# A change to a kernel

A Trainium2 kernel in raw Bass. Each change is traced through the code before it is run; then its result is given, and at the end why.

## The inputs

From the reference program:

~~~python
D_MODEL = 1024
BATCH = 1
SEQ = 1024
DEPTH = 1
DEC_BATCH = 8
DEC_SEQ = 4
PAST_LEN = 4096
PAGE_SIZE = 128
HEAD_DIM = 64
N_GROUPS = 3
HEADS_PER_GROUP = 4
N_HEADS = N_GROUPS * HEADS_PER_GROUP
D_ATT = N_HEADS * HEAD_DIM
D_ATT_OUT = HEADS_PER_GROUP * HEAD_DIM
WINDOWS = (128, 512, 2048)
DILATIONS = (1, 4, 16)
C_CONV = D_MODEL
CONV_WIDTH = 31
D_FF = -(-8 * D_MODEL // (3 * 256)) * 256
N_IN = 3 * D_ATT + 2 * C_CONV + 2 * D_MODEL
RMS_EPS = 1e-6
LN_EPS = 1e-5
NEG_INF = -1e30
ATT_SCALE = HEAD_DIM ** -0.5
kernel_name = "dilated_window_conformer_conv_gated_hybrid_step"
_drawn_inputs = setup_inputs
def setup_inputs(seed: int = 0) -> dict:
    key = jax.random.key(seed)
    ks = jax.random.split(key, 24)
    f32 = jnp.float32
    nrm = lambda k, shape, scale: jax.random.normal(k, shape, f32) * scale
    lens = [min(w, PAST_LEN) for w in WINDOWS]
    return {
        "x_prompt": nrm(ks[0], (BATCH, SEQ, D_MODEL), 1.0),
        "x_sample": nrm(ks[1], (DEC_BATCH, DEC_SEQ, D_MODEL), 1.0),
        "cache_kv_w128": nrm(ks[2], (DEPTH, DEC_BATCH, lens[0], 2, HEADS_PER_GROUP, HEAD_DIM), 1.0),
        "cache_kv_w512": nrm(ks[3], (DEPTH, DEC_BATCH, lens[1], 2, HEADS_PER_GROUP, HEAD_DIM), 1.0),
        "cache_kv_w2048": nrm(ks[4], (DEPTH, DEC_BATCH, lens[2], 2, HEADS_PER_GROUP, HEAD_DIM), 1.0),
        "state_conv": nrm(ks[5], (DEPTH, DEC_BATCH, CONV_WIDTH - 1, C_CONV), 0.5),
        "norm_mix_w": 1.0 + nrm(ks[6], (DEPTH, D_MODEL), 0.02),
        "w_in": nrm(ks[7], (DEPTH, D_MODEL, N_IN), D_MODEL ** -0.5),
        "q_norm_w": 1.0 + nrm(ks[8], (DEPTH, HEAD_DIM), 0.02),
        "k_norm_w": 1.0 + nrm(ks[9], (DEPTH, HEAD_DIM), 0.02),
        "w_att": nrm(ks[10], (DEPTH, D_ATT_OUT, D_MODEL), D_ATT_OUT ** -0.5),
        "conv_w": nrm(ks[11], (DEPTH, CONV_WIDTH, C_CONV), CONV_WIDTH ** -0.5),
        "conv_b": nrm(ks[12], (DEPTH, C_CONV), 0.02),
        "conv_ln_w": 1.0 + nrm(ks[13], (DEPTH, C_CONV), 0.02),
        "conv_ln_b": nrm(ks[14], (DEPTH, C_CONV), 0.02),
        "w_conv_out": nrm(ks[15], (DEPTH, C_CONV, D_MODEL), C_CONV ** -0.5),
        "w_out": nrm(ks[16], (DEPTH, D_MODEL, D_MODEL), D_MODEL ** -0.5),
        "norm_ffn_w": 1.0 + nrm(ks[17], (DEPTH, D_MODEL), 0.02),
        "w_gate_up": nrm(ks[18], (DEPTH, D_MODEL, 2 * D_FF), D_MODEL ** -0.5),
        "w_down": nrm(ks[19], (DEPTH, D_FF, D_MODEL), D_FF ** -0.5),
    }
def setup_inputs(seed=0):
    import zlib
    import numpy as np
    out = dict(_drawn_inputs(seed))
    spreads = {}
    factors = {'q_norm_w': 8.0,
     'k_norm_w': 3.685,
     'conv_b': 4.033,
     'conv_ln_w': 6.61,
     'conv_ln_b': 8.0,
     'norm_ffn_w': 4.034}
    for name, (base, spread) in spreads.items():
        noise = np.random.default_rng([zlib.crc32(name.encode()), seed]).standard_normal(out[name].shape)
        drawn = base * np.exp(spread * noise) if base else spread * noise
        out[name] = __import__('jax').numpy.asarray(drawn.astype(out[name].dtype))
    for name, factor in factors.items():
        out[name] = (out[name] * factor).astype(out[name].dtype)
    return out
~~~

## The kernel

This version passes the check below. Parts that the changes do not touch are left out, as marked.

~~~python
from contextlib import ExitStack
import concourse.bass as bass
from concourse import mybir
F32 = mybir.dt.float32
F32R = mybir.dt.float32r
ALU = mybir.AluOpType
ACT = mybir.ActivationFunctionType
AX_X = mybir.AxisListType.X
ds = bass.ds
P = 128
D = 1024
SEQ = 1024
DEC_B, DEC_S = 8, 4
NS = DEC_B * DEC_S
T = SEQ + NS
NCH = 3
CH = T // NCH
PC2 = SEQ - 2 * CH
KT = D // P
HD = 64
NG, NH = 3, 4
GW = NH * HD
DATT = NG * GW
WIN = (128, 512, 2048)
DIL = (1, 4, 16)
CW = 31
HIST = CW - 1
SEG = HIST + DEC_S
ULEN = HIST + SEQ + DEC_B * SEG
DFF = 2816
FT = DFF // P
SCALE = HD ** -0.5
RMS_EPS, LN_EPS = 1e-6, 1e-5
NEG = -1e30
OFF_Q = 0
OFF_UA = 3 * DATT
OFF_UB = OFF_UA + D
OFF_GA = OFF_UB + D
OFF_GB = OFF_GA + D
# ... lines 40 to 46 left out
NIT = FT // 2
NJOBS = FFN0 + 6 * NIT
# ... lines 49 to 52 left out
FREED_BY_ACT = KT
TAPS_GLU = 13
TAPS_QKV = 9
V_B, V_LW, V_LB, V_NF = CW, CW + 1, CW + 2, CW + 3
NVEC = CW + 4
SW = 256 + 8
def build(nc, a):
# ... lines 60 to 62 left out
    def at(name, shape, dt, offset):
        return nc.alloc_sbuf_tensor_at(name, shape, dt, offset=offset)
    def perm(name, shape, dt=F32):
        n = 4
        for s in shape[1:]:
            n *= s
        t = at(name, shape, dt, cursor[0])
        cursor[0] += (n + 31) // 32 * 32
        return t
    ident = perm("ident", [P, P])
# ... lines 73 to 76 left out
    smask = perm("smask", [P, NG, 2 * P])
    vec = perm("vec", [P, KT, NVEC])
    qkw = perm("qkw", [P, 2])
# ... lines 80 to 86 left out
    REG = KT * T * 4
    S1, S2, S3, S4, S5 = (R0 + i * REG for i in range(5))
    xhi = at("xhi", [P, KT, T], F32R, S1)
    xlo = at("xlo", [P, KT, T], F32R, S2)
    conv = at("conv", [P, KT, T], F32, S3)
    misc = S4
    zt = [at(f"zt{i}", [P, T], F32, misc + i * T * 4) for i in range(2)]
    sg = at("sg", [P, T], F32, misc + 2 * T * 4)
    sqb = at("sqb", [P, T], F32, misc + 3 * T * 4)
    rsb = at("rsb", [P, T], F32, misc + 4 * T * 4)
    U0 = misc + 5 * T * 4
    u = at("u", [P, KT, ULEN], F32, U0)
    utail = at("utail", [P, KT, NS], F32, misc + 2 * T * 4)
    urow = at("urow", [HIST, D], F32, U0 + KT * ULEN * 4 + 4096)
    urows = at("urows", [NS, D], F32, U0 + KT * ULEN * 4 + 8192)
    sprod = at("sprod", [P, DEC_B, DEC_S, CW], F32, U0 + KT * ULEN * 4)
    xtok = at("xtok", [P, KT + 1, D], F32, S3)
    wb = at("wb", [P, D], F32, S3 + 9 * D * 4)
    vrow = at("vrow", [P, D], F32, S3 + 10 * D * 4)
    srow = at("srow", [P, 2, D], F32, S3 + 11 * D * 4)
    assert S3 + 13 * D * 4 <= U0
    junk = at("junk", [P, D], F32, U0 + KT * ULEN * 4)
    qk = at("qk", [P, NG, 4, T], F32, S1)
    vt = [at(f"vt{i}", [P, 2, T], F32, S1 + (12 + 2 * i) * T * 4) for i in range(2)]
    othi = at("othi", [P, 2, T], F32R, S1 + 12 * T * 4)
    otlo = at("otlo", [P, 2, T], F32R, S1 + 14 * T * 4)
    o12 = at("o12", [P, 2, KT, SW], F32, S1)
    cur2 = [S4]
    def reg(name, shape, dt=F32):
        n = 4
        for x in shape[1:]:
            n *= x
        t = at(name, shape, dt, cur2[0])
        cur2[0] += (n + 31) // 32 * 32
        return t
# ... lines 122 to 159 left out
    aclo = [at(f"aclo{i}", [P, 2, T], F32R, S4 + (4 + 2 * i) * T * 4) for i in range(2)]
    sil = [at(f"sil{i}", [P, T], F32, S5 + i * T * 4) for i in range(2)]
    ytok = [at(f"ytok{i}", [P, D], F32, S5 + i * D * 4) for i in range(4)]
    ps = ctx.enter_context(nc.psum_tensor("ps", [P, 8, 512], F32))
    def sem(name):
        return ctx.enter_context(nc.semaphore(name))
    s_const = sem("s_const")
    s_ut, s_urow = sem("s_ut"), sem("s_urow")
    s_x = [sem(f"s_x{t}") for t in range(KT + 1)]
    s_ss, s_rs, s_xs, s_tr, s_ahi, s_alo = (sem(n) for n in ("s_ss", "s_rs", "s_xs", "s_tr", "s_ahi", "s_alo"))
    s_vt, s_vec, s_stt, s_stu, s_pad = (sem(n) for n in ("s_vt", "s_vec", "s_stt", "s_stu", "s_pad"))
    s_raw = [sem(f"s_raw{i}") for i in range(2)]
    s_hi, s_lo, s_pe = sem("s_hi"), sem("s_lo"), sem("s_pe")
    s_z = [sem(f"s_z{i}") for i in range(2)]
    s_zfd = [sem(f"s_zfd{i}") for i in range(2)]
    s_zfa = [sem(f"s_zfa{i}") for i in range(2)]
    s_sig, s_conv = sem("s_sig"), sem("s_conv")
# ... lines 177 to 190 left out
        sem(n) for n in ("s_prod", "s_sc", "s_row", "s_rowT", "s_rowt", "s_snew", "s_prow", "s_pexp", "s_ppT", "s_ptr", "s_pv", "s_kcf"))
# ... lines 192 to 197 left out
        sem(n) for n in ("s_xT", "s_xte", "s_x1c", "s_sqj", "s_sqs", "s_r2", "s_r2s", "s_n", "s_nhi", "s_nlo"))
# ... lines 199 to 202 left out
    def job_use(n):
        if n < ATT0:
            return n
        if n < CO0:
            return Z_ATT0 + 4 * (n - ATT0) + 3
        if n < FFN0 + 4:
            return Z_CO0 + n - CO0
        if n >= NJOBS - 2:
            return Z_FFN0 + 12 * NIT - (8 if n == NJOBS - 2 else 4) + 3
        k, i = (n - FFN0 - 4) % 6, (n - FFN0 - 4) // 6
        return Z_FFN0 + 4 + 12 * i + (0, 1, 2, 3, 7, 11)[k]
    def finished(eng, n):
        use = job_use(n)
        eng.wait_ge(s_z[use % 2], NCH * (use // 2 + 1))
    ATT_BLOCKS = [(g, b) for g in range(NG) for b in range(KT)]
    NB = len(ATT_BLOCKS)
    def two_key_blocks(g, b):
        return (g == 0 and b > 0) or (g == 1 and b % 2 == 1)
    KV_MOVES = []
# ... lines 222 to 224 left out
    MOVES = [(g, mv) for g in range(NG) for mv in KV_MOVES[g] + [("s", 0), ("s", 1)]]
    w_in = a["w_in"][0]
    scr_z = a["scr_z"]
    def win_cols(c0):
        return w_in[:, ds(c0, P)].rearrange("(k p) f -> p k f", p=P)
    scr_q, scr_o = a["scr_q"], a["scr_o"]
    NOUT_C = 1 + DEC_B + 1 + 4 + 16 + NG * DEC_B
    NCACHE = 2 * DEC_B + 4 * DEC_B + 1
    def tile_cols(w, c0):
        return w[0][:, ds(c0, P)].rearrange("(k p) f -> p k f", p=P)
    def att_half(h):
        return a["w_att"][0][:, h * 512:(h + 1) * 512].rearrange("(k p) f -> p k f", p=P)
    def down_half(i, h):
        return a["w_down"][0][ds(i * (2 * P), 2 * P), h * 512:(h + 1) * 512].rearrange("(k p) f -> p k f", p=P)
    def z(s, c):
        return ps[:, 3 * s + c, 0:CH]
    def cols(c):
        return slice(c * CH, (c + 1) * CH)
    def permuted(g, dst, src, c):
        d = DIL[g]
        n = CH if c < 2 else PC2
        if d == 1:
            return [(dst[:, cols(c)], src)]
        to = dst[:, 0:SEQ].rearrange("p (r i) -> p i r", r=d)[:, c * CH // d:(c * CH + n) // d, :]
        pairs = [(to, src[:, 0:n].rearrange("p (i r) -> p i r", r=d))]
        if c == 2:
            pairs.append((dst[:, SEQ:T], src[:, PC2:CH]))
        return pairs
    block = ctx.enter_context(nc.Block())
    @block.sync
    def _(sp):
        def load(slot, src, wait_lo=None):
            if wait_lo is not None:
                sp.wait_ge(s_lo, wait_lo)
            k = src.shape[1]
            sp.dma_start(raw[slot][:, :].rearrange("p (k f) -> p k f", k=k), src).then_inc(s_raw[slot], 16)
        for t in range(KT):
            sp.dma_start(xtok[:, t, :], a["x_prompt"][0, t * P:(t + 1) * P, :]).then_inc(s_x[t], 16)
            if t == 0:
                sp.dma_start(wb[:, :], a["norm_mix_w"].partition_broadcast(P).rearrange("q a d -> q (a d)")).then_inc(s_const, 16)
                sp.dma_start(ident[:, :], a["c_ident"]).then_inc(s_const, 16)
        sp.dma_start(xtok[0:NS, KT, :], a["x_sample"].rearrange("b s d -> (b s) d")).then_inc(s_x[KT], 16)
        sp.dma_start(vrow[0:CW, :], a["conv_w"][0]).then_inc(s_const, 16)
        for i, n in enumerate(("conv_b", "conv_ln_w", "conv_ln_b", "norm_ffn_w")):
            sp.dma_start(vrow[CW + i:CW + i + 1, :], a[n]).then_inc(s_const, 16)
        for h in range(2):
            sp.dma_start(srow[0:4 * HIST, h, :], a["state_conv"][0, 4 * h:4 * h + 4].rearrange("b r c -> (b r) c")).then_inc(s_const, 16)
        for t_, n_ in ((headmean, "c_headmean"), (allmean, "c_allmean"), (band, "c_band"), (pair, "c_pair")):
            sp.dma_start(t_[:, :], a[n_]).then_inc(s_const, 16)
        sp.dma_start(smask[:, :, :], a["c_smask"]).then_inc(s_const, 16)
        load(0, win_cols(OFF_UA))
        load(1, win_cols(OFF_UB))
        with nc.allow_non_contiguous_dma(reason="128 weights"):
            for i, n in enumerate(("q_norm_w", "k_norm_w")):
                for h in range(2):
                    sp.dma_start(qkw[HD * h:HD * h + HD, i:i + 1], a[n].rearrange("a d -> d a")).then_inc(s_const, 16)
        with sp.Fori(1, KT) as j:
            load(0, win_cols(j * P + OFF_UA), 2 * j - 1)
            load(1, win_cols(j * P + OFF_UB), 2 * j)
        def store(m):
            n = m - QKV0
            if n < 6 * NG:
                sp.wait_ge(s_ztd, NCH * (n + 1))
            else:
                sp.wait_ge(s_zta, NCH * (n - 6 * NG + 1))
            sp.dma_start(scr_z[n], zt[m % 2][:, :]).then_inc(s_zst[m % 2], 16)
# ... lines 291 to 306 left out
        for i in range(2):
            sp.wait_ge(s_zst[i], 16 * (ATT0 - QKV0) // 2)
            sp.wait_ge(s_z[i], NCH * (ATT0 // 2))
        def load_v(g):
            if g == 2:
                sp.wait_ge(s_vfree, 1)
            sp.dma_start(vt[g % 2][:, :, :], scr_z[6 * g + 4:6 * g + 6].rearrange("n p t -> p n t")).then_inc(s_vin[g % 2], 16)
# ... lines 314 to 316 left out
        sp.wait_ge(s_urow, 1)
        sp.dma_start(a["conv_prompt"][0, 0], urow[0:HIST, :]).then_inc(s_out, 16)
        sp.wait_ge(s_urow, 2)
        for b in range(DEC_B):
            sp.dma_start(a["conv_sample"][0, b, HIST - DEC_S:HIST, :], urows[DEC_S * b:DEC_S * b + DEC_S, :]).then_inc(s_out, 16)
        for g in range(NG):
            n = len(KV_MOVES[g]) + 2
# ... lines 324 to 333 left out
            else:
                for r in range(16):
                    sp.dma_start(out[r:SEQ:16, :], rows[HD * (r % 2):HD * (r % 2) + HD, r // 2, :]).then_inc(s_out, 16)
            for b in range(DEC_B):
                sp.dma_start(a[f"kv_sample{g}"][0, b, WIN[g] - DEC_S:WIN[g]].rearrange("t k h d -> t (k h d)"),
# ... lines 339 to 363 left out
        def cache_tile(n, kind, g, b):
            c = a[("cache_kv_w128", "cache_kv_w512", "cache_kv_w2048")[g]][0, b, :, kind].rearrange("t h d -> t (h d)")
            if n >= 4:
                if n - 4 < NG * DEC_B:
                    sp.wait_ge(s_prod, n - 4 + 1)
                else:
                    sp.wait_ge(s_kcf, n - 4 - NG * DEC_B + 1)
            if g == 0:
                sp.dma_start(kc[n % 4][:, 0, :], c).then_inc(s_kc[n % 4], 16)
            else:
                sp.dma_start(kc[n % 4][:, :, :], c.rearrange("(i r) d -> i r d", r=DIL[g])[:, 0:DEC_S, :]).then_inc(s_kc[n % 4], 16)
# ... lines 375 to 383 left out
        def gate_load(n):
            if n >= 2:
                if n - 2 < KT:
                    sp.wait_ge(s_zfd[(n - 2) % 2], NCH * (GATE0 // 2 + (n - 2) // 2 + 1))
                else:
                    sp.wait_ge(s_zfd[(n - 2) % 2], NCH * (GATE0 // 2 + (n - 2) // 2 + 1))
            else:
                sp.wait_ge(s_oTl, 6)
            src = 6 * NG + (2 * n if n < KT else 2 * (n - KT) + 1)
            sp.dma_start(sgs[n % 2][:, :], scr_z[src]).then_inc(s_sgs[n % 2], 16)
        def xj_load(j):
            if j >= 2:
                sp.wait_ge(s_xT, 3 * (j - 1))
            sp.dma_start(xj[j % 2][:, 0:KT, :], a["x_prompt"][0, :, j * P:(j + 1) * P].rearrange("(t p) f -> p t f", p=P)).then_inc(s_xj[j % 2], 16)
            sp.dma_start(xj[j % 2][0:NS, KT, :], a["x_sample"].rearrange("b s d -> (b s) d")[:, j * P:(j + 1) * P]).then_inc(s_xj[j % 2], 16)
# ... lines 399 to 426 left out
        for t in range(KT + 1):
# ... lines 428 to 430 left out
            dst = a["y_prompt"][0, t * P:(t + 1) * P, :] if t < KT else a["y_sample"].rearrange("b s d -> (b s) d")
            sp.dma_start(dst, ytok[t % 4][0:n, :]).then_inc(s_yst[t % 4], 16)
        for i in range(4):
            sp.wait_ge(s_yst[i], 16 * ((KT + 1 + 3 - i) // 4))
# ... lines 435 to 437 left out
    def _(pool):
        for g, name in enumerate(("cache_kv_w128", "cache_kv_w512", "cache_kv_w2048")):
            keep = WIN[g] - DEC_S
            for b in range(DEC_B):
                src = a[name][0, b, DEC_S:WIN[g]].rearrange("t k h d -> t (k h d)")
                dst = a[f"kv_sample{g}"][0, b, 0:keep].rearrange("t k h d -> t (k h d)")
                if g == 2:
                    for q in range(4):
                        pool.wait_ge(s_lo, FFN0 + 1 + (4 * b + q) * 2)
                        r = slice(q * keep // 4, (q + 1) * keep // 4)
                        pool.dma_start(dst[r, :], src[r, :]).then_inc(s_cache, 16)
                else:
                    pool.wait_ge(s_lo, (4 if g else 2) * b + 3)
                    pool.dma_start(dst, src).then_inc(s_cache, 16)
        pool.dma_start(a["conv_sample"][0, :, 0:HIST - DEC_S, :], a["state_conv"][0, :, DEC_S:HIST, :]).then_inc(s_cache, 16)
    NC0 = 2 + 5 + 2 + 1 + 4 + 4
    @block.tensor
    def _(pe):
        def split_products(out, w, k, rhs_hi, rhs_lo, first, last):
            wh, wl = w
            pe_mm = nc.tensor.matmul
            pe_mm(out, wh, rhs_hi, start=first, stop=False)
            pe_mm(out, wh, rhs_lo, start=False, stop=False)
            return pe_mm(out, wl, rhs_hi, start=False, stop=last)
        def wk(slot, k):
            return (whi[slot][:, k * P:(k + 1) * P], wlo[slot][:, k * P:(k + 1) * P])
        pe.wait_ge(s_const, 16 * NC0)
        for t in range(KT + 1):
            n = P if t < KT else NS
            pe.wait_ge(s_xs, t + 1)
            for h in range(2):
                grp = 2 * t + h
                if grp >= 4:
                    pe.wait_ge(s_alo, grp - 3)
                for k in range(4):
                    mm = nc.tensor.transpose(ps[:, grp % 4, k * n:(k + 1) * n],
                                             xtok[0:n, t, (4 * h + k) * P:(4 * h + k + 1) * P], ident[0:n, 0:n])
                mm.then_inc(s_tr, 1)
        for k in range(KT):
            mm = nc.tensor.transpose(ps[:, 4, k * NVEC:(k + 1) * NVEC], vrow[0:NVEC, k * P:(k + 1) * P], ident[0:NVEC, 0:NVEC])
        mm.then_inc(s_vt, 1)
        hn = 4 * HIST
        for k in range(KT):
            if k >= 2:
                pe.wait_ge(s_stu, k - 1)
            for h in range(2):
                mm = nc.tensor.transpose(ps[:, 5 + k % 2, h * hn:(h + 1) * hn], srow[0:hn, h, k * P:(k + 1) * P], ident[0:hn, 0:hn])
            mm.then_inc(s_stt, 1)
        def tile_job(slot, n, rhs_hi, rhs_lo, free=None, after=None):
            pe.wait_ge(s_lo, n + 1)
            for c in range(NCH):
                if free:
                    pe.wait_ge(free[0][slot], free[1] + c)
                for k in range(KT):
                    mm = split_products(z(slot, c), wk(slot, k), k, rhs_hi[:, k, cols(c)], rhs_lo[:, k, cols(c)], k == 0, k == KT - 1)
                mm.then_inc(s_z[slot], 1)
                if after:
                    after(c)
        pe.wait_ge(s_alo, 2 * (KT + 1))
        pe.wait_ge(s_stu, KT)
        for s in range(2):
            tile_job(s, s, xhi, xlo)
        with pe.Fori(1, KT) as j:
            for s in range(2):
                tile_job(s, 2 * j + s, xhi, xlo, (s_zfd, NCH * j - (NCH - 1)))
        with pe.Fori(0, NG) as g:
            for i in range(6):
                def mean_squares(c, i=i):
                    q = NCH * (i - 1) + c
                    pe.wait_ge(s_sq, 12 * g + (q + 1))
                    if q >= 2:
                        pe.wait_ge(s_sqrt, 12 * g + (q - 1))
                    nc.tensor.matmul(ps[:, 6 + q % 2, 0:CH], headmean[:, :], sqb[:, cols(c)], start=True, stop=True).then_inc(s_ssr, 1)
                tile_job(i % 2, 6 * g + (QKV0 + i), xhi, xlo, (s_zfd, 3 * NCH * g + (NCH * (QKV0 // 2 + i // 2 - 1) + 1)),
                         after=mean_squares if 1 <= i <= 4 else None)
# ... lines 513 to 540 left out
        for n, (g, mv) in enumerate(MOVES):
# ... lines 542 to 561 left out
            if mv == ("s", 1):
                nc.tensor.drain().then_inc(s_vfree, 1)
        def scores(n):
            g, b = ATT_BLOCKS[n]
            if n >= 2:
                pe.wait_ge(s_max, n - 1)
            w = 2 * P if two_key_blocks(g, b) else P
            k0 = (b + 1) * P - w
            for h in range(NH):
                r = slice(HD * (h % 2), HD * (h % 2) + HD)
                mm = nc.tensor.matmul(ps[:, 2 * (n % 2) + h % 2, (h // 2) * 256:(h // 2) * 256 + w], qk[r, g, h // 2, b * P:(b + 1) * P],
                                      qk[r, g, 2 + h // 2, k0:k0 + w], start=True, stop=True)
            mm.then_inc(s_S, 1)
        def turn_probs(n):
            g, b = ATT_BLOCKS[n]
            pe.wait_ge(s_P, n + 1)
            if n >= 1:
                pe.wait_ge(s_pta, n)
                pe.wait_ge(s_ptd, n)
            two = two_key_blocks(g, b)
            for x in range(2 if two else 1):
                for h in range(NH):
                    to = ps[:, 4 + x, h * P:(h + 1) * P] if two else ps[:, 4 + h // 2, (h % 2) * P:(h % 2 + 1) * P]
                    mm = nc.tensor.transpose(to, pb[:, n % 2, h, x * P:(x + 1) * P], ident[:, :])
            mm.then_inc(s_PT, 1)
        def weighted_sums(n):
            g, b = ATT_BLOCKS[n]
            pe.wait_ge(s_pta, n + 1)
            pe.wait_ge(s_ptd, n + 1)
            if n >= 2:
                pe.wait_ge(s_Oe, n - 1)
            nk = 2 if two_key_blocks(g, b) else 1
            for h in range(NH):
                for x in range(nk):
                    mm = nc.tensor.matmul(ps[:, 6 + n % 2, h * HD:(h + 1) * HD], pt[:, n % 2, x * NH + h, :],
                                          kv[:, g, b + 1 - nk + x, 1, h * HD:(h + 1) * HD], start=x == 0, stop=x == nk - 1)
            mm.then_inc(s_O, 1)
# ... lines 599 to 664 left out
        def turn_x(j, c):
            r = 3 * j + c
            if r >= 2:
                pe.wait_ge(s_xte, r - 1)
            if c == 0:
                pe.wait_ge(s_xj[j % 2], 32 * (j // 2 + 1))
            for x in range(4 if c < 2 else 1):
                n = P if c < 2 else NS
                mm = nc.tensor.transpose(ps[:, 6 + r % 2, x * P:x * P + n], xj[j % 2][0:n, 4 * c + x, :], ident[0:n, 0:n])
            mm.then_inc(s_xT, 1)
# ... lines 675 to 681 left out
        for c in range(NCH):
            if c == 2:
                pe.wait_ge(s_r2s, 1)
            nc.tensor.matmul(ps[:, 6 + c % 2, 0:CH], allmean[:, :], sqs[:, cols(c)], start=True, stop=True).then_inc(s_r2, 1)
        def down(i, n, zn, b, half):
            pe.wait_ge(s_lo, n + 1)
            for j in range(4):
                s = j % 2
                for c in range(NCH):
                    pe.wait_ge(s_zfd[s], NCH * zn + (NCH * (j // 2 - FREED_BY_ACT - 1) + c + 1))
                    for k in range(2):
                        w0 = k * 512 + j * P
                        mm = split_products(z(s, c), (whi[half][:, w0:w0 + P], wlo[half][:, w0:w0 + P]), k,
                                            achi[b][:, k, cols(c)], aclo[b][:, k, cols(c)], k == 0, k == 1)
                    mm.then_inc(s_z[s], 1)
        pe.wait_ge(s_nlo, KT)
        for t in range(4):
# ... lines 699 to 720 left out
    def _(act):
        def split_hi(slot, n, z2, first=False):
            act.wait_ge(s_raw[slot], 16 * z2 + 16)
            if isinstance(n, int) and n >= 2:
                finished(act, n - 2)
            elif not first:
                act.wait_ge(s_z[slot], NCH * z2)
            nc.scalar.copy(whi[slot][:, :], raw[slot][:, :]).then_inc(s_hi, 1)
        act.wait_ge(s_pad, 1)
        def stats(t):
            n = P if t < KT else NS
            act.wait_ge(s_x[t], 16)
            act.activation(junk[0:n, :], xtok[0:n, t, :], ACT.Square, accum_out=ss[0:n, t:t + 1])
            act.drain()
            act.activation(rs9[0:n, t:t + 1], ss[0:n, t:t + 1], ACT.Sqrt, bias=eps[0:n, 0:1], scale=1.0 / D).then_inc(s_rs, 1)
        def evac(t):
            n = P if t < KT else NS
            for h in range(2):
                act.wait_ge(s_tr, 2 * t + h + 1)
                act.copy(xhi[:, 4 * h:4 * h + 4, t * P:t * P + n],
                         ps[:, (2 * t + h) % 4, 0:4 * n].rearrange("p (k n) -> p k n", k=4)).then_inc(s_ahi, 1)
        for t in range(KT + 2):
            if t <= KT:
                stats(t)
            if t == 1:
                split_hi(0, 0, 0, first=True)
                split_hi(1, 1, 0, first=True)
            if t >= 1:
                evac(t - 1)
        def glu_sigmoid(j, first=False):
            split_hi(0, 2 * j + 2, j + 1)
            for c in range(NCH):
                act.wait_ge(s_z[1], NCH * j + (c + 1))
                if not first:
                    act.wait_ge(s_zfd[0], NCH * j + (c + 1 - NCH))
                act.activation(sg[:, cols(c)], z(1, c), ACT.Sigmoid).then_inc(s_sig, 1)
            split_hi(1, 2 * j + 3, j + 1)
        glu_sigmoid(0, first=True)
        with act.Fori(1, KT) as j:
            glu_sigmoid(j)
        for g in range(NG):
            for i in range(6):
                m = QKV0 + 6 * g + i
                s = m % 2
                for c in range(NCH):
                    if 1 <= i <= 4:
                        q = 12 * g + NCH * (i - 1) + c
                        act.wait_ge(s_ssr, q + 1)
                        if i > 1:
                            act.wait_ge(s_ztd, NCH * (m - 2 - QKV0) + c + 1)
                        act.activation(rsb[:, cols(c)], ps[:, 6 + q % 2, 0:CH], ACT.Sqrt, bias=eps[:, 0:1]).then_inc(s_sqrt, 1)
                    act.wait_ge(s_z[s], NCH * (m // 2) + c + 1)
                    if i < 4:
                        act.activation(sqb[:, cols(c)], z(s, c), ACT.Square).then_inc(s_sq, 1)
                split_hi(s, m + 2, m // 2 + 1)
        for j in range(KT):
            for s in range(2):
                m = GATE0 + 2 * j + s
                split_hi(s, m + 2, m // 2 + 1)
                for c in range(NCH):
                    act.wait_ge(s_z[s], NCH * (m // 2) + c + 1)
                    act.wait_ge(s_zst[s], 16 * ((m - QKV0) // 2))
                    act.activation(zt[s][:, cols(c)], z(s, c), ACT.Sigmoid).then_inc(s_zta, 1)
                    act.drain().then_inc(s_zfa[s], 1)
        act.wait_ge(s_ut, 1)
        act.copy(urow[:, :].rearrange("p (a b) -> p a b", a=2), ps[0:HIST, 0:2, :]).then_inc(s_urow, 1)
        act.wait_ge(s_ut, 2)
        act.copy(urows[:, :].rearrange("p (a b) -> p a b", a=2), ps[0:NS, 2:4, :]).then_inc(s_urow, 1)
# ... lines 789 to 796 left out
        for c in range(NCH):
            act.activation(lrs[:, cols(c)], ps[:, 4 + c, 0:CH], ACT.Sqrt, bias=eps[:, 1:2]).then_inc(s_ln["root"], 1)
        for k in range(KT):
            act.wait_ge(s_ln["norm"], k + 1)
            act.activation(conv[:, k, :], conv[:, k, :], ACT.Silu, bias=vec[:, k, V_LB:V_LB + 1], scale=vec[:, k, V_LW:V_LW + 1]).then_inc(s_ln["act"], 1)
        def move_out(eng, n, sem_):
            g, mv = MOVES[n]
# ... lines 804 to 819 left out
        def exps(n):
            g, b = ATT_BLOCKS[n]
            act.wait_ge(s_max, n + 1)
            w = 2 * P if two_key_blocks(g, b) else P
            row = o0[:, b, :] if g == 0 else ob[:, n % 4, :]
            for h in range(NH):
                last = act.activation(pb[:, n % 2, h, 0:w], pb[:, n % 2, h, 0:w], ACT.Exp, bias=nmx[:, n % 2, h:h + 1], scale=SCALE,
                                      accum_out=row[:, GW + NH + h:GW + NH + h + 1])
            last.then_inc(s_P, 1)
        def probs_out(n):
            g, b = ATT_BLOCKS[n]
            act.wait_ge(s_PT, n + 1)
            if n >= 2:
                act.wait_ge(s_O, n - 1)
            if two_key_blocks(g, b):
                act.copy(pt[:, n % 2, NH:2 * NH, :], ps[:, 5, :].rearrange("p (h q) -> p h q", h=NH)).then_inc(s_pta, 1)
            else:
                act.copy(pt[:, n % 2, 2:NH, :], ps[:, 5, 0:2 * P].rearrange("p (h q) -> p h q", h=2)).then_inc(s_pta, 1)
        def outputs(n):
            g, b = ATT_BLOCKS[n]
            act.wait_ge(s_O, n + 1)
            row = o0[:, b, :] if g == 0 else ob[:, n % 4, :]
            act.copy(row[:, 0:GW], ps[:, 6 + n % 2, 0:GW]).then_inc(s_Oe, 1)
# ... lines 843 to 872 left out
        for j in range(KT):
            for c in range(NCH):
                act.wait_ge(s_ht, NCH * j + c + 1)
                act.copy(hhi[:, j, cols(c)], ht[j % 2][:, cols(c)]).then_inc(s_hhi, 1)
            split_hi(j % 2, CO0 + j + 2, (CO0 + j + 2) // 2)
        def x_out(j, c):
            r = 3 * j + c
            act.wait_ge(s_xT, r + 1)
            if j >= 1:
                act.wait_ge(s_x1, NCH * j)
            n = 512 if c < 2 else NS
            act.copy(xtj[:, c * 512:c * 512 + n], ps[:, 6 + r % 2, 0:n]).then_inc(s_xte, 1)
# ... lines 885 to 892 left out
        for c in range(NCH):
            act.wait_ge(s_r2, c + 1)
            act.activation(sqs[:, cols(c)], ps[:, 6 + c % 2, 0:CH], ACT.Sqrt, bias=eps[:, 0:1]).then_inc(s_r2s, 1)
        for k in range(KT):
            act.wait_ge(s_n, k + 1)
            act.copy(nhi[:, k, :], ht[k % 2][:, :]).then_inc(s_nhi, 1)
        def ffn_up(e, n0, cc, after_first=True):
            for t in range(2):
                for c in range(NCH):
                    act.wait_ge(s_z[0], cc["z0"] + (NCH * t + c + 1))
                    if after_first:
                        act.wait_ge(s_alo2, cc["q"] + (NCH * (t - 2) + c + 1))
                    act.activation(sil[t][:, cols(c)], z(0, c), ACT.Silu).then_inc(s_sil, 1)
                split_at(0, n0 + 2 * t + 2, cc["r"] + (t + 1), cc["z0"] + NCH * (t + 1), 0)
                for c in range(NCH):
                    act.wait_ge(s_gt, cc["q"] + (NCH * t + c + 1))
                    act.copy(achi[e][:, t, cols(c)], sil[t][:, cols(c)]).then_inc(s_ahi2, 1)
                split_at(1, n0 + 2 * t + 3, cc["r"] + (t + 1), cc["z0"] + NCH * (t + 1), 1)
        def split_at(slot, n, r, zc, zs):
            act.wait_ge(s_raw[slot], 16 * r + 16)
            act.wait_ge(s_z[zs], zc)
            nc.scalar.copy(whi[slot][:, :], raw[slot][:, :]).then_inc(s_hi, 1)
        ffn_up(0, FFN0, {"z0": NCH * (Z_FFN0 // 2), "q": 0, "r": FFN0 // 2}, after_first=False)
        with act.Fori(0, (NIT - 1) // 2) as ii:
# ... lines 917 to 930 left out
    def _(dve):
        V = nc.vector
        def split_lo(slot, n, z2):
            dve.wait_ge(s_hi, n + 1)
            V.tensor_tensor(wlo[slot][:, :], raw[slot][:, :], whi[slot][:, :].bitcast(F32), ALU.subtract).then_inc(s_lo, 1)
        V.memset(eps[:, 0:1], RMS_EPS)
        V.memset(eps[:, 1:2], LN_EPS)
        V.memset(u[:, :, 0:HIST], 0.0).then_inc(s_pad, 1)
        dve.wait_ge(s_const, 16 * NC0)
        def scale(t):
            n = P if t < KT else NS
            dve.wait_ge(s_rs, t + 1)
            V.reciprocal(rs9[0:n, t:t + 1], rs9[0:n, t:t + 1])
            dve.drain()
            V.scalar_tensor_tensor(xtok[0:n, t, :], xtok[0:n, t, :], rs9[0:n, t:t + 1], wb[0:n, :], ALU.mult, ALU.mult).then_inc(s_xs, 1)
        def evac(t):
            n = P if t < KT else NS
            for h in range(2):
                dve.wait_ge(s_ahi, 2 * t + h + 1)
                dst = slice(t * P, t * P + n)
                V.tensor_tensor(xlo[:, 4 * h:4 * h + 4, dst], ps[:, (2 * t + h) % 4, 0:4 * n].rearrange("p (k n) -> p k n", k=4),
                                xhi[:, 4 * h:4 * h + 4, dst].bitcast(F32), ALU.subtract).then_inc(s_alo, 1)
        for t in range(KT + 2):
            if t <= KT:
                scale(t)
            if t == 2:
                split_lo(0, 0, 0)
                split_lo(1, 1, 0)
            if t >= 1:
                evac(t - 1)
        dve.wait_ge(s_vt, 1)
        V.tensor_copy(vec[:, :, :], ps[:, 4, 0:KT * NVEC].rearrange("p (k v) -> p k v", k=KT)).then_inc(s_vec, 1)
        for k in range(KT):
            dve.wait_ge(s_stt, k + 1)
            V.tensor_copy(u[:, k, HIST + SEQ:].rearrange("p (b r) -> p b r", b=DEC_B)[:, :, 0:HIST],
                          ps[:, 5 + k % 2, 0:DEC_B * HIST].rearrange("p (b r) -> p b r", b=DEC_B)).then_inc(s_stu, 1)
        def tap(k, tau):
            dve.drain()
            dst, src, w = conv[:, k, 0:SEQ], u[:, k, tau:tau + SEQ], vec[:, k, tau:tau + 1]
            if tau == 0:
                return V.tensor_scalar(dst, src, w, vec[:, k, V_B:V_B + 1], ALU.mult, ALU.add)
            return V.scalar_tensor_tensor(dst, src, w, dst, ALU.mult, ALU.add)
        for j in range(KT):
            split_lo(0, 2 * j + 2, j + 1)
            for c in range(NCH):
                dve.wait_ge(s_sig, NCH * j + c + 1)
                dve.wait_ge(s_z[0], NCH * j + c + 1)
                n = CH if c < 2 else PC2
                last = V.tensor_tensor(u[:, j, HIST + c * CH:HIST + c * CH + n], z(0, c)[:, 0:n], sg[:, c * CH:c * CH + n], ALU.mult)
                if c == 2:
                    last = V.tensor_tensor(u[:, j, HIST + SEQ:].rearrange("p (b r) -> p b r", b=DEC_B)[:, :, HIST:SEG],
                                           z(0, c)[:, n:CH].rearrange("p (b s) -> p b s", b=DEC_B),
                                           sg[:, SEQ:T].rearrange("p (b s) -> p b s", b=DEC_B), ALU.mult)
                last.then_inc(s_zfd[0], 1)
                dve.drain().then_inc(s_zfd[1], 1)
            split_lo(1, 2 * j + 3, j + 1)
            for tau in range(TAPS_GLU):
                tap(j, tau)
        def qkv_out(m, c):
            g, i, s = (m - QKV0) // 6, (m - QKV0) % 6, m % 2
            if i < 4:
                dve.wait_ge(s_sqrt, 12 * g + NCH * i + c + 1)
                V.reciprocal(rsb[:, cols(c)], rsb[:, cols(c)])
                dve.drain()
            if m - QKV0 >= 2:
                dve.wait_ge(s_zst[s], 16 * ((m - QKV0) // 2))
            dve.wait_ge(s_z[s], NCH * (m // 2) + c + 1)
            for (dst, src), (_, r) in zip(permuted(g, zt[s], z(s, c), c), permuted(g, zt[s], rsb[:, cols(c)], c)):
                if i < 4:
                    last = V.scalar_tensor_tensor(dst, src, qkw[:, i // 2:i // 2 + 1], r, ALU.mult, ALU.mult)
                else:
                    last = V.tensor_copy(dst, src)
            last.then_inc(s_ztd, 1)
            dve.drain().then_inc(s_zfd[s], 1)
# ... lines 1005 to 1035 left out
        V.tensor_copy(utail[:, :, :].rearrange("p k (b s) -> p k b s", b=DEC_B),
                      u[:, :, HIST + SEQ:].rearrange("p k (b r) -> p k b r", b=DEC_B)[:, :, :, HIST:SEG]).then_inc(s_utail, 1)
        dve.wait_ge(s_ln["mean"], NCH)
        for k in range(KT):
# ... lines 1040 to 1068 left out
        def probs_in(n):
            g, b = ATT_BLOCKS[n]
            dve.wait_ge(s_PT, n + 1)
            if n >= 2:
                dve.wait_ge(s_O, n - 1)
            w = NH if two_key_blocks(g, b) else 2
            V.tensor_copy(pt[:, n % 2, 0:w, :], ps[:, 4, 0:w * P].rearrange("p (h q) -> p h q", h=w)).then_inc(s_ptd, 1)
# ... lines 1076 to 1122 left out
        def by_head(x):
            return x.rearrange("p t (h d) -> p t h d", h=NH)
# ... lines 1125 to 1144 left out
        def gated_a(j):
            for c in range(NCH):
                dve.wait_ge(s_sgs[j % 2], 16 * (j // 2 + 1))
                dve.wait_ge(s_z[j % 2], NCH * ((Z_ATT0 + j) // 2) + c + 1)
                V.tensor_tensor(ha[:, j, cols(c)], z(j % 2, c), sgs[j % 2][:, cols(c)], ALU.mult).then_inc(s_zfd[j % 2], 1)
# ... lines 1150 to 1195 left out
        def ffn_up(e, n0, cc):
            for t in range(2):
                split_lo(0, n0 + 2 * t + 2, 0)
                for c in range(NCH):
                    dve.wait_ge(s_sil, cc["q"] + (NCH * t + c + 1))
                    dve.wait_ge(s_z[1], cc["z0"] + (NCH * t + c + 1))
                    V.tensor_tensor(sil[t][:, cols(c)], z(1, c), sil[t][:, cols(c)], ALU.mult).then_inc(s_gt, 1)
                    dve.drain().then_inc(s_zfd[0], 1)
                    dve.drain().then_inc(s_zfd[1], 1)
                    dve.wait_ge(s_ahi2, cc["q"] + (NCH * t + c + 1))
                    V.tensor_tensor(aclo[e][:, t, cols(c)], sil[t][:, cols(c)], achi[e][:, t, cols(c)].bitcast(F32), ALU.subtract).then_inc(s_alo2, 1)
                split_lo(1, n0 + 2 * t + 3, 0)
        def ffn_down(half, z0):
            for j in range(4):
                s = j % 2
                for c in range(NCH):
                    dve.wait_ge(s_z[s], z0 + (NCH * (j // 2) + c + 1))
                    V.tensor_tensor(x1[:, 4 * half + j, cols(c)], x1[:, 4 * half + j, cols(c)], z(s, c), ALU.add).then_inc(s_zfd[s], 1)
# ... lines 1214 to 1234 left out
INPUTS = ["x_prompt", "x_sample", "cache_kv_w128", "cache_kv_w512", "cache_kv_w2048", "state_conv", "norm_mix_w", "w_in",
          "q_norm_w", "k_norm_w", "w_att", "conv_w", "conv_b", "conv_ln_w", "conv_ln_b", "w_conv_out", "w_out",
          "norm_ffn_w", "w_gate_up", "w_down"]
OUTS = [("y_prompt", (1, SEQ, D)), ("y_sample", (DEC_B, DEC_S, D))]
# ... lines 1239 to 1250 left out
    smask = np.zeros((P, NG, 2 * P))
# ... lines 1252 to 1257 left out
def kernel(**inputs):
# ... lines 1259 to 1265 left out
    for n, v in given.items():
        arrays[n] = v
        a[n] = nc.dram_tensor(n, v.shape, mybir.dt.from_np(v.dtype), kind="ExternalInput").ap()
    a["scr_z"] = nc.dram_tensor("scr_z", (ATT0 - QKV0, P, T), F32, kind="Internal").ap()
    a["scr_q"] = nc.dram_tensor("scr_q", (NG, 3, NS, GW), F32, kind="Internal").ap()
    a["scr_o"] = nc.dram_tensor("scr_o", (2, SEQ, SW), F32, kind="Internal").ap()
    for n, shape in OUTS:
        a[n] = nc.dram_tensor(n, shape, F32, kind="ExternalOutput").ap()
# ... lines 1274 to 1277 left out
~~~

## The check

Each version is built for the chip and then run in the instruction-level simulator with its race detector on. The run must end, and the outputs must be finite and agree with the reference within bounds. A version can fail by a data race, a semaphore race, a deadlock, NaN or inf, wrong values, a read of memory that it has not written, or a refusal by the build. The simulator fills memory that was never written with NaN and refuses most reads of bytes that still belong to an earlier tile.

## Change 1, to the kernel above

~~~diff
--- before.py
+++ after.py
@@ -163,7 +163,7 @@
     ps = ctx.enter_context(nc.psum_tensor("ps", [P, 8, 512], F32))
     def sem(name):
         return ctx.enter_context(nc.semaphore(name))
-    s_const = sem("s_const")
+    s_const, s_wb, s_ident, s_mats, s_qkw = (sem(n) for n in ("s_const", "s_wb", "s_ident", "s_mats", "s_qkw"))
     s_ut, s_urow = sem("s_ut"), sem("s_urow")
     s_x = [sem(f"s_x{t}") for t in range(KT + 1)]
     s_ss, s_rs, s_xs, s_tr, s_ahi, s_alo = (sem(n) for n in ("s_ss", "s_rs", "s_xs", "s_tr", "s_ahi", "s_alo"))
@@ -261,24 +261,27 @@
         for t in range(KT):
             sp.dma_start(xtok[:, t, :], a["x_prompt"][0, t * P:(t + 1) * P, :]).then_inc(s_x[t], 16)
             if t == 0:
-                sp.dma_start(wb[:, :], a["norm_mix_w"].partition_broadcast(P).rearrange("q a d -> q (a d)")).then_inc(s_const, 16)
-                sp.dma_start(ident[:, :], a["c_ident"]).then_inc(s_const, 16)
+                sp.dma_start(wb[:, :], a["norm_mix_w"].partition_broadcast(P).rearrange("q a d -> q (a d)")).then_inc(s_wb, 16)
+                sp.dma_start(ident[:, :], a["c_ident"]).then_inc(s_ident, 16)
+            if t == 2:
+                load(0, win_cols(OFF_UA))
+                load(1, win_cols(OFF_UB))
         sp.dma_start(xtok[0:NS, KT, :], a["x_sample"].rearrange("b s d -> (b s) d")).then_inc(s_x[KT], 16)
         sp.dma_start(vrow[0:CW, :], a["conv_w"][0]).then_inc(s_const, 16)
         for i, n in enumerate(("conv_b", "conv_ln_w", "conv_ln_b", "norm_ffn_w")):
             sp.dma_start(vrow[CW + i:CW + i + 1, :], a[n]).then_inc(s_const, 16)
         for h in range(2):
             sp.dma_start(srow[0:4 * HIST, h, :], a["state_conv"][0, 4 * h:4 * h + 4].rearrange("b r c -> (b r) c")).then_inc(s_const, 16)
+        load(0, win_cols(P + OFF_UA), 1)
+        load(1, win_cols(P + OFF_UB), 2)
         for t_, n_ in ((headmean, "c_headmean"), (allmean, "c_allmean"), (band, "c_band"), (pair, "c_pair")):
-            sp.dma_start(t_[:, :], a[n_]).then_inc(s_const, 16)
-        sp.dma_start(smask[:, :, :], a["c_smask"]).then_inc(s_const, 16)
-        load(0, win_cols(OFF_UA))
-        load(1, win_cols(OFF_UB))
+            sp.dma_start(t_[:, :], a[n_]).then_inc(s_mats, 16)
+        sp.dma_start(smask[:, :, :], a["c_smask"]).then_inc(s_mats, 16)
         with nc.allow_non_contiguous_dma(reason="128 weights"):
             for i, n in enumerate(("q_norm_w", "k_norm_w")):
                 for h in range(2):
-                    sp.dma_start(qkw[HD * h:HD * h + HD, i:i + 1], a[n].rearrange("a d -> d a")).then_inc(s_const, 16)
-        with sp.Fori(1, KT) as j:
+                    sp.dma_start(qkw[HD * h:HD * h + HD, i:i + 1], a[n].rearrange("a d -> d a")).then_inc(s_qkw, 16)
+        with sp.Fori(2, KT) as j:
             load(0, win_cols(j * P + OFF_UA), 2 * j - 1)
             load(1, win_cols(j * P + OFF_UB), 2 * j)
         def store(m):
@@ -450,7 +453,8 @@
                     pool.wait_ge(s_lo, (4 if g else 2) * b + 3)
                     pool.dma_start(dst, src).then_inc(s_cache, 16)
         pool.dma_start(a["conv_sample"][0, :, 0:HIST - DEC_S, :], a["state_conv"][0, :, DEC_S:HIST, :]).then_inc(s_cache, 16)
-    NC0 = 2 + 5 + 2 + 1 + 4 + 4
+    NC0 = 5 + 2
+    TURN_BANKS = (6, 7, 2, 5)
     @block.tensor
     def _(pe):
         def split_products(out, w, k, rhs_hi, rhs_lo, first, last):
@@ -461,8 +465,7 @@
             return pe_mm(out, wl, rhs_hi, start=False, stop=last)
         def wk(slot, k):
             return (whi[slot][:, k * P:(k + 1) * P], wlo[slot][:, k * P:(k + 1) * P])
-        pe.wait_ge(s_const, 16 * NC0)
-        for t in range(KT + 1):
+        def turn_tokens(t):
             n = P if t < KT else NS
             pe.wait_ge(s_xs, t + 1)
             for h in range(2):
@@ -470,18 +473,41 @@
                 if grp >= 4:
                     pe.wait_ge(s_alo, grp - 3)
                 for k in range(4):
-                    mm = nc.tensor.transpose(ps[:, grp % 4, k * n:(k + 1) * n],
+                    mm = nc.tensor.transpose(ps[:, TURN_BANKS[grp % 4], k * n:(k + 1) * n],
                                              xtok[0:n, t, (4 * h + k) * P:(4 * h + k + 1) * P], ident[0:n, 0:n])
                 mm.then_inc(s_tr, 1)
+        def first_chunk(slot, c):
+            pe.wait_ge(s_lo, slot + 1)
+            pe.wait_ge(s_alo, 2 * min(KT + 1, ((c + 1) * CH + P - 1) // P))
+            for k in range(KT):
+                mm = split_products(z(slot, c), wk(slot, k), k, xhi[:, k, cols(c)], xlo[:, k, cols(c)], k == 0, k == KT - 1)
+            mm.then_inc(s_z[slot], 1)
+        pe.wait_ge(s_ident, 16)
+        for t in range(4):
+            turn_tokens(t)
+        first_chunk(0, 0)
+        turn_tokens(4)
+        first_chunk(1, 0)
+        turn_tokens(5)
+        turn_tokens(6)
+        first_chunk(0, 1)
+        turn_tokens(7)
+        first_chunk(1, 1)
+        turn_tokens(8)
+        first_chunk(0, 2)
+        first_chunk(1, 2)
+        pe.wait_ge(s_const, 16 * NC0)
         for k in range(KT):
-            mm = nc.tensor.transpose(ps[:, 4, k * NVEC:(k + 1) * NVEC], vrow[0:NVEC, k * P:(k + 1) * P], ident[0:NVEC, 0:NVEC])
+            mm = nc.tensor.transpose(ps[:, 6, k * NVEC:(k + 1) * NVEC], vrow[0:NVEC, k * P:(k + 1) * P], ident[0:NVEC, 0:NVEC])
         mm.then_inc(s_vt, 1)
         hn = 4 * HIST
         for k in range(KT):
             if k >= 2:
                 pe.wait_ge(s_stu, k - 1)
+            if k == 1:
+                pe.wait_ge(s_vec, 1)
             for h in range(2):
-                mm = nc.tensor.transpose(ps[:, 5 + k % 2, h * hn:(h + 1) * hn], srow[0:hn, h, k * P:(k + 1) * P], ident[0:hn, 0:hn])
+                mm = nc.tensor.transpose(ps[:, 7 - k % 2, h * hn:(h + 1) * hn], srow[0:hn, h, k * P:(k + 1) * P], ident[0:hn, 0:hn])
             mm.then_inc(s_stt, 1)
         def tile_job(slot, n, rhs_hi, rhs_lo, free=None, after=None):
             pe.wait_ge(s_lo, n + 1)
@@ -493,15 +519,13 @@
                 mm.then_inc(s_z[slot], 1)
                 if after:
                     after(c)
-        pe.wait_ge(s_alo, 2 * (KT + 1))
-        pe.wait_ge(s_stu, KT)
-        for s in range(2):
-            tile_job(s, s, xhi, xlo)
         with pe.Fori(1, KT) as j:
             for s in range(2):
                 tile_job(s, 2 * j + s, xhi, xlo, (s_zfd, NCH * j - (NCH - 1)))
         with pe.Fori(0, NG) as g:
             for i in range(6):
+                if i == 0:
+                    pe.wait_ge(s_mats, 16 * 5)
                 def mean_squares(c, i=i):
                     q = NCH * (i - 1) + c
                     pe.wait_ge(s_sq, 12 * g + (q + 1))
@@ -738,7 +762,7 @@
             for h in range(2):
                 act.wait_ge(s_tr, 2 * t + h + 1)
                 act.copy(xhi[:, 4 * h:4 * h + 4, t * P:t * P + n],
-                         ps[:, (2 * t + h) % 4, 0:4 * n].rearrange("p (k n) -> p k n", k=4)).then_inc(s_ahi, 1)
+                         ps[:, TURN_BANKS[(2 * t + h) % 4], 0:4 * n].rearrange("p (k n) -> p k n", k=4)).then_inc(s_ahi, 1)
         for t in range(KT + 2):
             if t <= KT:
                 stats(t)
@@ -936,7 +960,7 @@
         V.memset(eps[:, 0:1], RMS_EPS)
         V.memset(eps[:, 1:2], LN_EPS)
         V.memset(u[:, :, 0:HIST], 0.0).then_inc(s_pad, 1)
-        dve.wait_ge(s_const, 16 * NC0)
+        dve.wait_ge(s_wb, 16)
         def scale(t):
             n = P if t < KT else NS
             dve.wait_ge(s_rs, t + 1)
@@ -948,7 +972,7 @@
             for h in range(2):
                 dve.wait_ge(s_ahi, 2 * t + h + 1)
                 dst = slice(t * P, t * P + n)
-                V.tensor_tensor(xlo[:, 4 * h:4 * h + 4, dst], ps[:, (2 * t + h) % 4, 0:4 * n].rearrange("p (k n) -> p k n", k=4),
+                V.tensor_tensor(xlo[:, 4 * h:4 * h + 4, dst], ps[:, TURN_BANKS[(2 * t + h) % 4], 0:4 * n].rearrange("p (k n) -> p k n", k=4),
                                 xhi[:, 4 * h:4 * h + 4, dst].bitcast(F32), ALU.subtract).then_inc(s_alo, 1)
         for t in range(KT + 2):
             if t <= KT:
@@ -958,12 +982,13 @@
                 split_lo(1, 1, 0)
             if t >= 1:
                 evac(t - 1)
-        dve.wait_ge(s_vt, 1)
-        V.tensor_copy(vec[:, :, :], ps[:, 4, 0:KT * NVEC].rearrange("p (k v) -> p k v", k=KT)).then_inc(s_vec, 1)
-        for k in range(KT):
-            dve.wait_ge(s_stt, k + 1)
-            V.tensor_copy(u[:, k, HIST + SEQ:].rearrange("p (b r) -> p b r", b=DEC_B)[:, :, 0:HIST],
-                          ps[:, 5 + k % 2, 0:DEC_B * HIST].rearrange("p (b r) -> p b r", b=DEC_B)).then_inc(s_stu, 1)
+        def conv_params():
+            dve.wait_ge(s_vt, 1)
+            V.tensor_copy(vec[:, :, :], ps[:, 6, 0:KT * NVEC].rearrange("p (k v) -> p k v", k=KT)).then_inc(s_vec, 1)
+            for k in range(KT):
+                dve.wait_ge(s_stt, k + 1)
+                V.tensor_copy(u[:, k, HIST + SEQ:].rearrange("p (b r) -> p b r", b=DEC_B)[:, :, 0:HIST],
+                              ps[:, 7 - k % 2, 0:DEC_B * HIST].rearrange("p (b r) -> p b r", b=DEC_B)).then_inc(s_stu, 1)
         def tap(k, tau):
             dve.drain()
             dst, src, w = conv[:, k, 0:SEQ], u[:, k, tau:tau + SEQ], vec[:, k, tau:tau + 1]
@@ -984,8 +1009,12 @@
                 last.then_inc(s_zfd[0], 1)
                 dve.drain().then_inc(s_zfd[1], 1)
             split_lo(1, 2 * j + 3, j + 1)
+            if j == 0:
+                conv_params()
             for tau in range(TAPS_GLU):
                 tap(j, tau)
+        dve.wait_ge(s_qkw, 16 * 4)
+        dve.wait_ge(s_mats, 16 * 5)
         def qkv_out(m, c):
             g, i, s = (m - QKV0) // 6, (m - QKV0) % 6, m % 2
             if i < 4:
~~~

### Trace

1. The diff in order.
   - Semaphores: `s_const` is split into `s_const`, `s_wb`, `s_ident`, `s_mats` and `s_qkw`.
   - SP: `wb` and `ident` count on their own semaphores. Weight loads 0/1 move after `xtok` tile 2, and loads 2/3 come before the matrices. `Fori` starts at 2.
   - `NC0` becomes 7. `TURN_BANKS = (6, 7, 2, 5)`.
   - PE: token transposes go to `TURN_BANKS`. New `first_chunk` calls are interleaved and placed ahead of the `vrow` and `srow` transposes, which use banks 6 and 7/6. Two waits and the two opening tile jobs are removed, and a `s_mats` wait is added in the QKV loop.
   - ACT `evac`: bank renamed.
   - DVE: `s_wb` wait, bank rename, `conv_params` moved into GLU trip j=0 before the taps, and `s_qkw`/`s_mats` waits before QKV.

2. Semaphore counts. `s_const` now gets 1 (`conv_w`) + 4 vectors + 2 `srow` = 7 DMAs, 112 = `16 * NC0`. `s_mats` gets 4 + 1 = 5, waited at 80. `s_qkw` gets 4, waited at 64. `s_wb` and `s_ident` get 16 each. All are full totals, so no partial DMA count can satisfy a wait.

3. Does a second load race on `s_raw[0]`? Load 2 is issued after `s_lo >= 1`. That follows `split_hi(0, 0, 0)` having waited for 16, and DVE having read `raw[0]`. The count goes 16 then 32, with one load in flight per slot. `Fori` from j=2 waits for 3 and 4, matching jobs 2 and 3. This closes.

4. Does the new SP wait on `s_lo` form a cycle? `s_lo` 1 needs `scale(2)` (the `xtok` loads and `wb`, all issued earlier), `evac(0)` on ACT and DVE (PE's turn of token 0 and so `ident`, issued earlier), `raw[0]` (issued earlier) and ACT's `split_hi` at t=1, which precedes its `evac(0)`. None of these needs the matrices. No cycle.

5. PE startup by hand. z(s,c) is bank 3s+c, with CH = 352.
   - Tokens 0 to 3 fill banks 6,7 / 2,5 / 6,7 / 2,5. Group 4 waits `s_alo >= 1` and group 6 waits for 3.
   - `first_chunk(0, 0)` waits `s_alo >= 2*3 = 6`, i.e. tokens 0-2, columns 0..383, covering 352.
   - c=1: 2*6 = 12, columns to 767, covering 704. Token 5 is turned before it.
   - c=2: 2*min(9, 9) = 18, everything.
   - Chunks 0 and 1 use banks 0, 3, 1, 4, disjoint from the turning banks. Chunk 2 uses banks 2 and 5, last used by token 7 (groups 14, 15), whose evacuation is inside the 18. No bank conflict and no missing column.

6. Could DVE and PE block each other? DVE at t=3 runs `evac(2)`, needing `s_tr` 5 and 6, produced before `first_chunk(0, 0)`. Token 4 needs `s_xs` 5 from DVE t=4, whose `scale(4)` precedes `evac(3)`. Later tokens follow the same pattern. No cycle.

7. Banks 6 and 7 afterwards. The `vrow` transpose writes bank 6, whose group 16 was evacuated by `s_alo` 18. `srow` k=0 goes to bank 7 (group 17, likewise). k=1 goes to bank 6 after `s_vec >= 1`, and k=2 to bank 7 after `s_stu >= 1`. The dropped `s_stu >= KT` wait is covered, since jobs of j=2 need `s_zfd` counts that DVE produces after `conv_params`. Closes in PSUM.

8. Does `vec` exist before the first tap? `conv_params` precedes the taps on DVE, and `tap` opens with `dve.drain()`. Closes.

9. The removed order has a second role: previously every PE read of `vrow` and `srow` preceded the first `s_z` increment. Which buffers are reused by readers of `s_z`? Offsets per partition relative to S3:
   - REG = 8*1056*4 = 33792, so S4 = misc = S3 + 33792.
   - `sg` = misc + 2*4224 = S3 + 42240, ending at 46464.
   - `vrow` = S3 + 10*4096 = 40960, ending at 45056.
   - `srow` = S3 + 11*4096 = 45056, ending at 53248.
   So `sg` overlies `vrow` bytes 42240..45055 (its columns from 320 on) and the first 1408 bytes of `srow` (half h=0, columns 0..351). Only R0 is unprinted, and it cancels.

10. Who writes `sg` first? ACT in `glu_sigmoid(0, first=True)`: `split_hi(0, 2, 1)` waits `s_raw[0] >= 32` and `s_z[0] >= 3`. Then `act.wait_ge(s_z[1], 1)` and `act.activation(sg[:, cols(c)], z(1, c), ACT.Sigmoid)`. These `s_z` increments now come from the `first_chunk` calls. The PE reads of `vrow[0:NVEC, ...]` and `srow[0:hn, h, ...]` come after `first_chunk(1, 2)` and a `s_const` wait.

11. Is there any other wait between them? ACT has waited on `s_pad`, `s_x`, `s_tr`, `s_raw` and `s_z`, none of which follows `s_vt` or `s_stt`. `s_tr` comes only from token turns. For c=0, `sg` 0..351 is bytes 42240..43647, inside `vrow` columns 320..671 on partitions 0..34, which the transposes at k=2..5 read. For c=2 the write is 45056..46463, in `srow` h=0 columns 0..351, read at k=0..2.

12. The DMAs are ordered with ACT, though not by `s_const`. ACT never waits `s_const`. But it waits for load 2 in full (`s_raw[0] >= 32`), which SP issued after the `vrow` and `srow` loads and which runs on all 16 engines; by the Trainium skill's DMA page each engine's increment lands only after its earlier writes, so load 2's full count shows that the `vrow` and `srow` transfers landed. That leaves no second unordered pair over the same bytes.

13. Practical timing: after s_z[0] reaches 3, PE still runs `first_chunk(1, 2)`, 24 matmuls of 352 columns. ACT needs only `split_hi` and then writes `sg` c=0, since s_z[1] is already 2. The overwrite may therefore come before the `vrow` transposes. The conv weights for channels 320 on would then hold sigmoid values, giving finite wrong numbers, but the missing order exists on every schedule.

14. Other aliases: `conv` k=0, written by taps, overlaps `xtok`, whose turns all finished before chunk 2. `zt` over `wb`/`xtok` is first written in QKV, after DVE's uses. Both close.

15. Weighing: banks, counts and cycles all close. The uncovered fault is `sg` over `vrow` and `srow`, with ACT's write unordered against PE reads. The race detector should report that before any output comparison. Wrong values are the lesser alternative.

Verdict before the run: it fails with a data race (chance of passing: 4 in 100).

### Result

The version failed with a data race.

~~~text
RaceCondition: Single-core race (core 0)
READ(vrow_81) without proper synchronization with prior op WRITE(sg_71) which is Activation instruction #40, but this READ is only synchronized with Activation instructions through #38.
Prior Instruction I-6047 : ACT Activation wait:S[s_z1]>=1 out=[dt.float32@sg_71_set:[[1056, 128], [1, 352]]] in=[dt.float32@ps_set+1536:[[4096, 128], [1, 352]], 0, 1, 0] func=ActivationFunctionType.Sigmoid  update:S[s_sig]++1
Current Instruction I-1175 :  PE Matmult out=[dt.float32@ps_set+3142:[[4096, 128], [1, 35]]] in=[dt.float32@ident_49_set:[[128, 35], [1, 35]], dt.float32@vrow_81_set+256:[[1024, 35], [1, 128]]] start_tensor_calc=True stop_tensor_calc=True is_transpose=True tile_size=(64, 128) tile_position=(0, 0) 
~~~

## Trying a fix

Steps 9 to 13 found it: Activation #40, updating `s_sig`, writes `sg` columns 0..351, and PE's transpose reads `vrow` columns 256..383, unordered. Waiting on the transposes would close a loop through `conv_params`, which follows `s_sig`; moving `sg` off `vrow` and `srow` clears the PE pairs.

~~~diff
--- before.py
+++ after.py
@@ -92,5 +92,5 @@
     misc = S4
     zt = [at(f"zt{i}", [P, T], F32, misc + i * T * 4) for i in range(2)]
-    sg = at("sg", [P, T], F32, misc + 2 * T * 4)
+    sg = at("sg", [P, T], F32, misc)
     sqb = at("sqb", [P, T], F32, misc + 3 * T * 4)
     rsb = at("rsb", [P, T], F32, misc + 4 * T * 4)
~~~

`sg` now covers S3 + 33792 to 38016: the end of `xtok` tile 8, part of `wb`, and `zt[0]`. ACT's wait for `s_z[0] >= 3` follows every token turn and every `scale`, so old readers are done. DVE first writes `zt[0]` in QKV, after its last printed `sg` read. No wait or count changes. The risks are a left-out use of `sg` and a second race hidden behind this one. Chance of passing: 86 in 100.

The patched version passed the check.

The run confirms that `sg` at `misc` leaves no reported race and right outputs in the simulator; the patched version was not run on a chip. The patch cures the fault and keeps all of change 1. It gives up `sg`'s separation from `zt[0]`, `wb` and tile 8 of `xtok`. In the printed lines ACT's wait on `s_z[0]` and the GLU-before-QKV order make this sharing safe; for the lines left out only the pass speaks. The loop that the try names comes from the `srow` transposes: a wait on `s_vt` alone closes none, while one on `s_stt` >= 3, needed before the c=2 write, does.

## Why change 1 failed

The message reports a READ that is not synchronized with a WRITE to the same bytes. Two such accesses need an order, and here the kernel needs the READ first. Before the change, PE queue order and `pe.wait_ge(s_stu, KT)` gave that order, so any `s_z` count vouched for both sets of transposes. The Trainium skill's overview also calls unsynced concurrent access to the same memory a real hazard. A chip could likewise transpose sigmoid values into `vec` (not run).

The trace in hindsight. The verdict before the run was right, and steps 9 to 11 decided it. Step 14 names `zt` over `wb`/`xtok` but omits that `zt[1]` also covers `vrow` columns 0..319, and that `sqb` and `rsb` cover `srow` from byte 1408 on; their QKV writes are ordered later all the same. The `srow` overlap of step 11 is not in the message. The patched version does not have it, because `sg` no longer touches `vrow` or `srow`. The pass supports the bank, count and cycle closures of steps 2 to 8 in the simulator only.

To carry over. When a producer's work is moved ahead of other reads on its queue, list every buffer overlaid on those reads' operands and check that its writer's wait still implies the reads are done.
